# A change to a kernel

A Trainium2 kernel in Tile for eight cores. Each change is traced through the code before it is run; then its result is given, and at the end why.

## The inputs

From the reference program:

~~~python
D_MODEL = 1024
BATCH = 1
SEQ = 2048
DEPTH = 1
D_SSM = D_MODEL
SSM_HEAD_DIM = 64
SSM_HEADS = D_SSM // SSM_HEAD_DIM
SSM_GROUPS = 2
SSM_STATE = 128
CONV_WIDTH = 5
CHUNK = 128
D_XBC = D_SSM + 2 * SSM_GROUPS * SSM_STATE
ATTN_HEAD_DIM = 64
ATTN_HEADS = D_MODEL // ATTN_HEAD_DIM
ATTN_KV_HEADS = 4
D_ATTN = ATTN_HEADS * ATTN_HEAD_DIM
D_KV = ATTN_KV_HEADS * ATTN_HEAD_DIM
WINDOW = 128
BLOCK = 128
D_MIX = D_SSM + D_ATTN
D_FF = 4 * D_MODEL
EPS = 1e-6
IN_SIZES = (D_SSM, D_XBC, 2 * SSM_HEADS, D_ATTN, D_KV, D_KV)
D_IN = sum(IN_SIZES)
IN_OFFSETS = tuple(int(o) for o in np.cumsum(IN_SIZES)[:-1])
kernel_name = "hybrid_ssd_swa_encoder_layer"
_drawn_inputs = setup_float32
def setup_float32(seed: int = 0) -> dict:
    key = jax.random.key(0)
    ks = jax.random.split(key, 18)
    f32 = jnp.float32
    nrm = lambda k, shape, scale: jax.random.normal(k, shape, f32) * scale
    gain = lambda k, shape: 1.0 + 0.05 * jax.random.normal(k, shape, f32)
    dt0 = jnp.exp(jax.random.uniform(ks[5], (DEPTH, 2, SSM_HEADS), f32,
                                     jnp.log(1e-3), jnp.log(1e-1)))
    dt_bias = dt0 + jnp.log(-jnp.expm1(-dt0))
    a_log = jnp.log(jax.random.uniform(ks[6], (DEPTH, 2, SSM_HEADS), f32, 1.0, 16.0))
    return {
        "x": nrm(ks[0], (BATCH, SEQ, D_MODEL), 1.0),
        "norm_mix_pre": gain(ks[1], (DEPTH, D_MODEL)),
        "w_in": nrm(ks[2], (DEPTH, D_MODEL, D_IN), D_MODEL ** -0.5),
        "conv_w": nrm(ks[3], (DEPTH, CONV_WIDTH, D_XBC), CONV_WIDTH ** -0.5),
        "conv_b": nrm(ks[4], (DEPTH, D_XBC), 0.01),
        "dt_bias": dt_bias,
        "a_log": a_log,
        "d_skip": gain(ks[7], (DEPTH, SSM_HEADS)),
        "ssm_norm": gain(ks[8], (DEPTH, D_SSM)),
        "attn_sink": nrm(ks[9], (DEPTH, ATTN_HEADS), 0.5),
        "w_out": nrm(ks[10], (DEPTH, D_MIX, D_MODEL), D_MIX ** -0.5),
        "norm_mix_post": gain(ks[11], (DEPTH, D_MODEL)),
        "norm_mlp_pre": gain(ks[12], (DEPTH, D_MODEL)),
        "w_up": nrm(ks[13], (DEPTH, D_MODEL, D_FF), D_MODEL ** -0.5),
        "w_down": nrm(ks[14], (DEPTH, D_FF, D_MODEL), D_FF ** -0.5),
        "norm_mlp_post": gain(ks[15], (DEPTH, D_MODEL)),
    }
def setup_float32(seed=0):
    import zlib
    import numpy as np
    out = dict(_drawn_inputs(seed))
    spreads = {}
    factors = {'conv_b': 4.877, 'd_skip': 3.48, 'attn_sink': 8.0}
    for name, (base, spread) in spreads.items():
        noise = np.random.default_rng([zlib.crc32(name.encode()), seed]).standard_normal(out[name].shape)
        drawn = base * np.exp(spread * noise) if base else spread * noise
        out[name] = __import__('jax').numpy.asarray(drawn.astype(out[name].dtype))
    for name, factor in factors.items():
        out[name] = (out[name] * factor).astype(out[name].dtype)
    return out
def setup_inputs():
    return {k: jnp.asarray(v).astype(jnp.bfloat16) for k, v in setup_float32(0).items()}
~~~

## The kernel

This version passes the check below. Parts that the changes do not touch are left out, as marked.

~~~python
import numpy as np
import ml_dtypes
import concourse.bass as bass
import concourse.tile as tile
from concourse import mybir
from concourse.libnrt import PhysicalAddress, get_dma_mask_from_physical, logical_to_physical_core_id
AF = mybir.ActivationFunctionType
OP = mybir.AluOpType
BF = mybir.dt.bfloat16
FH = mybir.dt.float16
F32 = mybir.dt.float32
EPS = 1e-6
D = 1024
NH = 16
def input_shard_spec():
    return {}
def _consts():
    i = np.arange(128)
    le = (i[:, None] <= i[None, :]).astype(np.float64)
    ge = (i[:, None] >= i[None, :]).astype(np.float64)
    lt = (i[:, None] < i[None, :]).astype(np.float64)
    gt = (i[:, None] > i[None, :]).astype(np.float64)
# ... lines 23 to 41 left out
class Plan:
    def __init__(self, engines, slots):
        self.free = dict(engines)
        self.slots = {k: [[0.0] * n, 0] for k, n in slots.items()}
        self.steps = []
    def add(self, name, eng, dur, deps, fn, acq=(), rel=(), pri=50, at=0.0):
        self.steps.append(dict(name=name, eng=eng if isinstance(eng, tuple) else (eng,), dur=dur, deps=deps, fn=fn,
                               acq=acq, rel=rel, pri=pri, at=at))
        return name
    def run(self):
        end, held = {}, {}
        known = {st_["name"] for st_ in self.steps}
        left = sorted(self.steps, key=lambda st_: st_["pri"])
        order = []
        while left:
            best = None
            for st_ in left:
                if any(d not in end for d in st_["deps"]):
                    assert all(d in known for d in st_["deps"]), st_["deps"]
                    continue
                slot_t, ok = 0.0, True
                for tag, key in st_["acq"]:
                    ring, n = self.slots[tag]
                    v = ring[n % len(ring)]
                    if v is None:
                        ok = False
                        break
                    slot_t = max(slot_t, v + 0.1)
                if not ok:
                    continue
                for k, e in enumerate(st_["eng"]):
                    dep_t = max([st_["at"]] + [end[d][0] + (0.2 if end[d][1] != e else 0.06) for d in st_["deps"]])
                    dur = st_["dur"][k] if isinstance(st_["dur"], tuple) else st_["dur"]
                    start = max(self.free[e], dep_t, slot_t)
                    key = (round(start / 0.15), st_["pri"], start + dur)
                    if best is None or key < best[0]:
                        best = (key, start, dur, e, st_)
            assert best is not None, [st_["name"] for st_ in left]
            _, start, dur, e, st_ = best
            left.remove(st_)
            self.free[e] = start + dur
            end[st_["name"]] = (start + dur, e)
            for tag, key in st_["acq"]:
                ring, n = self.slots[tag]
                ring[n % len(ring)] = None
                held[key] = (tag, n % len(ring))
                self.slots[tag][1] = n + 1
            for key in st_["rel"]:
                tag, n = held.pop(key)
                self.slots[tag][0][n] = start + dur
            order.append((start, len(order), e, st_))
        for start, _, e, st_ in order:
            st_["fn"](e)
        return order
def kernel(tc, ins, outs):
    nc = tc.nc
    V, S, G, T = nc.vector, nc.scalar, nc.gpsimd, nc.tensor
# ... lines 99 to 105 left out
    wp = st.enter_context(tc.tile_pool(name="w", bufs=6))
    cp = st.enter_context(tc.tile_pool(name="const", bufs=1))
    ps = st.enter_context(tc.psum_pool(name="ps", bufs=8))
    NB = {"pj": 2, "s": 2, "pt": 2, "sd": 2}
    def psum(tag, shape, dt=F32, name="ps"):
        return ps.tile(shape, dt, name=name, tag=tag, bufs=NB[tag])
    def flat(ap):
        return ap.rearrange("p a b -> p (a b)")
    p_small = st.enter_context(tc.tile_pool(name="small", bufs=4))
    p1c = ExitStack()
    p1 = p1c.enter_context(tc.tile_pool(name="p1", bufs=1))
    p1r = p1c.enter_context(tc.tile_pool(name="p1r", bufs=2))
    wi, wo, wu, wd = ins["w_in"][0], ins["w_out"][0], ins["w_up"][0], ins["w_down"][0]
    def w_load(src, n, name, after=None):
        k = src.shape[0] // 128
        t = wp.tile([128, k, n], BF, name=name, tag="w")
        dm = nc.sync.dma_start(out=t[:], in_=src.rearrange("(c p) n -> p c n", p=128))
        if after is not None:
            tc.add_manual_dep(dm.ins, after.ins.name, mybir.DependencyInfo(mybir.DependencyClass.Sync, mybir.DependencyReason.DATA),
                              reason="weights behind the state exchange")
        return t
    hT = p1.tile([128, 8, 512], BF, name="hT")
    pid = nc.sync.partition_id()
    x = ins["x"]
    def k2tile(shape, name, dt=BF):
        return p1.tile(shape, dt, name=name, tag="k2", bufs=9)
    xt = [k2tile([128, D], f"x{j}") for j in range(4)]
    offs = [(pid * 256 + 1920) % 2048, pid * 256, pid * 256 + 128, (pid * 256 + 256) % 2048]
    vec = cp.tile([84, 128], BF, name="vec")
    nc.scalar.dma_start(out=vec[0:8, :], in_=ins["norm_mix_pre"][0].rearrange("(c p) -> c p", p=128))
    cb = cp.tile([128, 128], BF, name="cb")
# ... lines 137 to 140 left out
    flag = cp.tile([128, 20], F32, name="flag")
# ... lines 142 to 145 left out
    w_dt = cp.tile([128, 8, 32], BF, name="w_dt")
# ... lines 147 to 152 left out
    def bc_load(name, ap, n, dt=BF):
        t = cp.tile([128, n], dt, name=name)
        nc.sync.dma_start(out=t[:], in_=ap.partition_broadcast(128))
        return t
    dtb = bc_load("dtb", ins["dt_bias"][0].rearrange("a h -> (a h)"), 32)
    alg = bc_load("alg", ins["a_log"][0].rearrange("a h -> (a h)"), 32)
    ch = cp.tile([128, 640], FH, name="ch")
    nc.sync.dma_start(out=ch[:], in_=ch_d[:, :])
    gt_h, lt_h, le_h, ge_h, ones_h = (ch[:, 128 * i:128 * i + 128] for i in range(5))
    cbr = cp.tile([12, 128], BF, name="cbr")
    nc.sync.dma_start(out=cbr[:], in_=ins["conv_b"][0].rearrange("(c p) -> c p", p=128))
    dskb = cp.tile([128, 8], BF, name="dskb")
# ... lines 165 to 168 left out
    dist = cp.tile([128, 2, 384], BF, name="dist")
# ... lines 170 to 176 left out
    vecT = cp.tile([128, 84], F32, name="vecT")
    V.tensor_copy(vecT[:], vps[:])
    nmix, nssm, nmlp = vecT[:, 0:8], vecT[:, 68:76], vecT[:, 76:84]
    cwh = cp.tile([128, 60], F32, name="cwh")
    V.tensor_scalar(cwh[:], vecT[:, 8:68], 0.5, None, op0=OP.mult)
    def rstd_of(ss, name, scale=1.0 / D, eps=EPS, n=1):
        v = p_small.tile([128, n], F32, name=name + "v", tag="rs_v")
        V.tensor_scalar(v[:], ss, scale, eps, op0=OP.mult, op1=OP.add)
        r = p_small.tile([128, n], F32, name=name + "r", tag="rs_r")
        G.tensor_tensor(r[:], v[:], nhalf[:, 0:n], op=OP.pow)
        return r
    hts = [k2tile([128, D], f"h{j}") for j in range(4)]
    for pair in ((1, 2), (0, 3)):
        for j in pair:
            ss = p_small.tile([128, 1], F32, name=f"ss{j}", tag="ss")
            junk = p1r.tile([128, D], BF, name=f"junk{j}", tag="r2", bufs=3)
            if j in (1, 0):
                S.activation(junk[:], xt[j][:], AF.Square, accum_out=ss[:])
            else:
                V.scalar_tensor_tensor(junk[:], xt[j][:], 1.0, xt[j][:], op0=OP.mult, op1=OP.mult, accum_out=ss[:])
            r = rstd_of(ss[:], f"rx{j}")
            if j in (0, 3):
# ... lines 199 to 219 left out
    qT = p1.tile([128, 8, 256], BF, name="qT")
    def q_proj(i):
        pp = psum("pj", [128, 256], F32, f"qps{i}")
        for c in range(8):
            T.matmul(pp[:], w_q[i // 4][:, c, 128 * (i % 4):128 * (i % 4) + 128], hT[:, c, 128:384], start=c == 0, stop=c == 7)
        S.activation(qT[:, i, :], pp[:], AF.Copy, scale=flag[:, 4 + i:5 + i])
    for i in range(4):
        q_proj(i)
    u = p1.tile([128, 2, 32], F32, name="u")
    V.tensor_tensor(u[:], dps[:], dtb[:].unsqueeze(1).to_broadcast([128, 2, 32]), op=OP.add)
    au = p1.tile([128, 2, 32], F32, name="au")
# ... lines 231 to 233 left out
    dt = p1.tile([128, 2, 32], F32, name="dt")
    V.scalar_tensor_tensor(dt[:], u[:], 0.0, au[:], op0=OP.max, op1=OP.add)
    aexp = p1.tile([128, 32], F32, name="aexp")
    S.activation(aexp[:], alg[:], AF.Exp)
    dA0 = p1.tile([128, 2, 32], F32, name="dA0")
    V.scalar_tensor_tensor(dA0[:], dt[:], -1.0, aexp[:].unsqueeze(1).to_broadcast([128, 2, 32]), op0=OP.mult, op1=OP.mult)
    dA = p1.tile([128, 2, 32], FH, name="dA")
    V.tensor_scalar(dA[:], dA0[:], -60000.0, None, op0=OP.max)
    dAf = p1.tile([128, 2, 32], F32, name="dAf")
    V.tensor_copy(dAf[:], dA[:])
    nsnk = p1.tile([128, NH], F32, name="nsnk")
    V.tensor_scalar(nsnk[:], snk[:], -1.0, None, op0=OP.mult)
    dec = p1.tile([128, 2, 96], F32, name="dec")
# ... lines 247 to 254 left out
    wfb = p1.tile([128, 2, 32], F32, name="wfb")
    V.tensor_tensor(wfb[:], dec[:, :, 32:64], dt[:], op=OP.mult)
    mixT = cp.tile([128, 16, 256], BF, name="mixT")
    bcn = p1.tile([128, 4, 256], BF, name="bcn")
    xs = p1.tile([128, 8, 256], BF, name="xs")
    kT = p1.tile([128, 4, 512], BF, name="kT")
    vt = p1.tile([128, 4, 4, 65], BF, name="vt")
# ... lines 262 to 278 left out
    class Att:
        def __init__(self, c, g):
            self.c, self.g = c, g
            self.sp, self.sb, self.tp = {}, {}, {}
        def score(self, j):
            c, g, h = self.c, self.g, 4 * self.g + j
            if j == 0:
                self.nm = p1r.tile([128, 4], F32, name=f"nm{c}{g}", tag="nm")
                self.P = p1r.tile([128, 4, 384], BF, name=f"P{c}{g}", tag="P", bufs=2)
            hs = slice(64 * (h % 2), 64 * (h % 2) + 64)
            self.sp[j] = psum("s", [128, 384], F32, f"sp{c}{h}")
            T.matmul(self.sp[j][:], qT[hs, h // 2, 128 * c:128 * c + 128], kT[hs, g, 128 * c:128 * c + 384], start=True, stop=True)
        def prob(self, j):
            c, g, h = self.c, self.g, 4 * self.g + j
            slope = 2.0 ** (-8.0 * (h + 1) / NH)
            sb = p1r.tile([128, 384], F32, name=f"sb{c}{h}", tag="sb", bufs=2)
            V.tensor_tensor_reduce(sb[:], self.sp[j][:], dist[:, c, :], -slope, nsnk[:, h:h + 1], OP.add, OP.min, self.nm[:, j:j + 1])
            self.sb[j] = sb
        def expo(self, j):
            S.activation(self.P[:, j, :], self.sb[j][:], AF.Exp, bias=self.nm[:, j:j + 1], scale=-1.0)
        def sink_a(self):
            c, g = self.c, self.g
            self.es = p1r.tile([128, 4], F32, name=f"es{c}{g}", tag="es")
            V.tensor_tensor(self.es[:], self.nm[:], snk[:, 4 * g:4 * g + 4], op=OP.add)
        def sink_e(self):
            S.activation(self.es[:], self.es[:], AF.Exp)
        def turn_t(self, jj):
            c, g = self.c, self.g
            if jj == 0:
                self.PT = p1r.tile([128, 4, 3, 128], BF, name=f"PT{c}{g}", tag="PT", bufs=2)
            tp_ = psum("pt", [128, 2, 3, 128], BF, f"ptp{c}{g}{jj}")
            for j in range(2):
                for kb in range(3):
                    T.transpose(tp_[:, j, kb, :], self.P[:, 2 * jj + j, 128 * kb:128 * kb + 128], ident)
            self.tp[jj] = tp_
        def turn_c(self, jj, eng):
            tp_ = self.tp[jj]
            o, i_ = self.PT[:, 2 * jj:2 * jj + 2].rearrange("p a b c -> p (a b c)"), tp_[:].rearrange("p a b c -> p (a b c)")
            if eng is V:
                V.tensor_copy(o, i_)
            else:
                S.copy(o, i_)
        def av_t(self):
            c, g = self.c, self.g
            op_ = psum("pt", [128, 4, 65], F32, f"op{c}{g}")
            for j in range(4):
                for kb in range(3):
                    T.matmul(op_[:, j, :], self.PT[:, j, kb, :], vt[:, c + kb, g, :], start=kb == 0, stop=kb == 2)
            self.op = op_
        def av_v(self):
            c, g, op_ = self.c, self.g, self.op
            den = p1r.tile([128, 4], F32, name=f"den{c}{g}", tag="den")
            V.tensor_tensor(den[:], self.es[:], op_[:, :, 64], op=OP.add)
            V.reciprocal(den[:], den[:])
            self.ya = p1r.tile([128, 256], BF, name=f"ya{c}{g}", tag="ya")
            V.tensor_tensor(self.ya[:].rearrange("p (j d) -> p j d", j=4), op_[:, :, 0:64],
                            den[:].unsqueeze(2).to_broadcast([128, 4, 64]), op=OP.mult)
        def store_t(self):
            c, g = self.c, self.g
            yp = psum("pt", [128, 2, 128], BF, f"yap{c}{g}")
            for ct in range(2):
                T.transpose(yp[:, ct, :], self.ya[:, 128 * ct:128 * ct + 128], ident)
            self.yap = yp
        def store_c(self):
            c, g = self.c, self.g
            S.copy(mixT[:, 8 + 2 * g:10 + 2 * g, 128 * c:128 * c + 128], self.yap[:])
    def attention(c, gs):
        for g in gs:
            at = Att(c, g)
            for j in range(4):
                at.score(j)
                at.prob(j)
                at.expo(j)
            at.sink_a()
            at.sink_e()
            for jj in range(2):
                at.turn_t(jj)
                at.turn_c(jj, V if jj == 0 and g % 2 == 0 else S)
            at.av_t()
            at.av_v()
            at.store_t()
            at.store_c()
    diags = {}
    def diag_of(ct):
        dg = p1.tile([128, 5, 128], BF, name=f"diag{ct}", tag="diag", bufs=4)
        for tp in range(5):
            sc = cwh[:, tp * 12 + ct:tp * 12 + ct + 1]
            if tp == 4:
                S.activation(dg[:, tp, :], ident, AF.Copy, scale=sc)
            elif tp % 2 == 1:
                V.tensor_scalar(dg[:, tp, :], ident, sc, None, op0=OP.mult)
            else:
                G.tensor_scalar(dg[:, tp, :], ident, sc, 1.0, op0=OP.mult, op1=OP.mult)
        return dg
    def xbc(ct):
        if ct >= 8:
            w, o = w_bc, (ct - 8) * 128
        else:
            w, o = w_xs[ct // 4], (ct % 4) * 128
        dg = diag_of(ct)
        pp = psum("pj", [128, 260], F32, f"xbc{ct}")
        for c in range(8):
            T.matmul(pp[:], w[:, c, o:o + 128], hT[:, c, 126:386], start=c == 0, stop=c == 7)
        xb = p1r.tile([128, 260], BF, name=f"xb{ct}", tag="xb", bufs=3)
        if ct % 2 == 0:
            V.tensor_copy(xb[:], pp[:])
        else:
            S.copy(xb[:], pp[:])
        cps = psum("sd", [128, 256], F32, f"cps{ct}")
        for tp in range(5):
            T.matmul(cps[:], dg[:, tp, :], xb[:, tp:tp + 256], start=tp == 0, stop=False)
        T.matmul(cps[:], cbr[:], ident[0:12, ct:ct + 1].to_broadcast([12, 256]), start=False, stop=True)
        th = p1r.tile([128, 256], BF, name=f"th{ct}", tag="th", bufs=2)
        S.activation(th[:], cps[:], AF.Tanh)
        dst = bcn[:, ct - 8, :] if ct >= 8 else xs[:, ct, :]
        V.scalar_tensor_tensor(dst, th[:], 1.0, cps[:], op0=OP.add, op1=OP.mult)
    L = p1.tile([128, 2, 16, 128], BF, name="L")
    def decay_mats(c):
        for h0 in range(0, 16, 4):
            rf = p1r.tile([128, 4, 128], FH, name=f"rf{c}{h0}", tag="rf", bufs=2)
            rb = p1r.tile([128, 4, 128], FH, name=f"rb{c}{h0}", tag="rb", bufs=2)
# ... lines 400 to 411 left out
    dskf = p1.tile([128, 8], F32, name="dskf")
    V.tensor_copy(dskf[:], dskb[:])
    snd = p1.tile([128, 8, 264], BF, name="snd", tag="snd")
    s0 = p1.tile([128, 2, 1024], BF, name="s0")
    sndv = snd[:, :, 0:256].rearrange("p r (d f) -> p r d f", d=2)
    CBm, Bt = [], []
# ... lines 418 to 421 left out
    for c in range(2):
# ... lines 423 to 426 left out
        bt = p1.tile([128, 256], BF, name=f"bt{c}")
# ... lines 428 to 432 left out
        cbm = p1.tile([128, 2, 2, 128], BF, name=f"cbm{c}")
# ... lines 434 to 436 left out
    X = [k2tile([128, NH, 64], f"X{c}") for c in range(2)]
    XW = [[k2tile([128, NH, 64], f"xw{d}{c}") for d in range(2)] for c in range(2)]
    XF = [[k2tile([128, NH, 64], f"x{d}{c}") for d in range(2)] for c in range(2)]
    def xmul(eng, out, c, g, coef):
        hh = slice(8 * g, 8 * g + 8)
        eng.tensor_tensor(out[:, hh, :], X[c][:, hh, :], coef[:, hh].unsqueeze(2).to_broadcast([128, 8, 64]), op=OP.mult)
    ydiag, Ms, yz, sq, off_mm = {}, {}, {}, {}, {}
    def decay_mul(c, g, eng):
        for q in range(2):
            h0 = 8 * g + 4 * q
            Mf = p1r.tile([128, 4, 128], BF, name=f"Mf{c}{h0}", tag="Mf", bufs=2)
            Mb = p1r.tile([128, 4, 128], BF, name=f"Mb{c}{h0}", tag="Mb", bufs=2)
            for d, M in ((0, Mf), (1, Mb)):
                mi = eng.tensor_tensor(M[:], L[:, c, h0:h0 + 4, :], CBm[c][:, d, g, :].unsqueeze(1).to_broadcast([128, 4, 128]), op=OP.mult)
                if eng is G and c:
                    tc.add_manual_dep(mi.ins, off_mm[0, 0, 0, "s"].ins.name,
                                      mybir.DependencyInfo(mybir.DependencyClass.NoSync, mybir.DependencyReason.DATA),
                                      reason="behind the state exchange")
            Ms[c, g, q] = (Mf, Mb)
    for g in range(2):
        if g == 1:
            decay_mul(0, 0, G)
# ... lines 459 to 474 left out
        for d in range(2):
# ... lines 476 to 481 left out
            tm = p1r.tile([128, 8, 64], F32, name=f"stm{d}{g}", tag="pt", bufs=1)
            V.tensor_tensor(tm[:], fa[:],
                            dec[:, second, 64 + 16 * d + 8 * g:64 + 16 * d + 8 * g + 8].unsqueeze(2).to_broadcast([128, 8, 64]),
                            op=OP.mult)
            V.tensor_tensor(sndv[:, 4 * g:4 * g + 4, d, :], tm[:].rearrange("p (r a) b -> p r (a b)", a=2),
                            fb[:].rearrange("p (r a) b -> p r (a b)", a=2), op=OP.add)
    dprod = p1.tile([128, 2, 16], F32, name="dprod")
# ... lines 489 to 497 left out
    dskd = p1.tile([128, 8, 128], BF, name="dskd")
    for ct in range(8):
        S.activation(dskd[:, ct, :], ident, AF.Copy, scale=dskf[:, ct:ct + 1])
    rcv = p1.tile([128, 8, 264], BF, name="rcv")
# ... lines 502 to 506 left out
    ret = p1.tile([128, 8, 2, 2, 64], BF, name="ret", tag="snd")
    rv = rcv[:, :, 0:256].rearrange("p r (d a f) -> p r d a f", d=2, a=2)
    rdt = p1.tile([128, 8, 4], F32, name="rdt")
    rd = rdt[:].rearrange("p r (d a) -> p r d a", d=2)
    rcv2 = p1.tile([128, 8, 256], BF, name="rcv2")
    pv = rcv2[:].rearrange("p r (d f) -> p r d f", d=2)
    def scan():
        G.memset(ret[:, 0, 0], 0.0)
        G.memset(ret[:, 7, 1], 0.0)
        V.tensor_tensor(rdt[:], rcv[:, :, 256:260], rcv[:, :, 260:264], op=OP.add)
        for i in range(7):
            for d in range(2):
                r, to = (i, i + 1) if d == 0 else (7 - i, 6 - i)
                if i == 0:
                    V.tensor_copy(ret[:, to, d], rv[:, r, d])
                else:
                    for a in range(2):
                        V.scalar_tensor_tensor(ret[:, to, d, a], ret[:, r, d, a], rd[:, r, d, a:a + 1], rv[:, r, d, a],
                                               op0=OP.mult, op1=OP.add)
    def exchange_back():
        with tc.collective(replica_groups=grp, shared_outs=[rcv2[:]], sems=1) as cc:
            (sem,) = cc.sems
            cc.remote_dma_broadcast_einops(rcv2[:], ret[:].rearrange("p r d a f -> p r (d a f)"), remote_sem=sem,
                                           rearrange="R p S f -> S p R f")
            cc.wait_inc(sem, 16, acquire=[rcv2[:]])
    eoff = p1.tile([128, 2, 32], F32, name="eoff")
    for d in range(2):
        first, second = (0, 1) if d == 0 else (1, 0)
        dd = slice(16 * d, 16 * d + 16)
        V.tensor_copy(eoff[:, first, dd], dec[:, first, dd])
        V.tensor_tensor(eoff[:, second, dd], dec[:, second, dd], dec[:, first, 64 + 16 * d:80 + 16 * d], op=OP.mult)
    zg = [p1.tile([128, D], BF, name=f"zg{t}") for t in range(2)]
    zp = {}
    def gate_mm(t, i, q):
        if q == 0:
            zp[t, i] = psum("pj", [128, 512], F32, f"zps{t}{i}")
        for c in (2 * q, 2 * q + 1):
            T.matmul(zp[t, i][:], hT[:, c, 128 + 128 * t:256 + 128 * t], w_z[i][:, c, :], start=c == 0, stop=c == 7)
    def gate_tanh(t, i):
        zp[t, i, "th"] = th = p1r.tile([128, 512], BF, name=f"zth{t}{i}", tag="yc", bufs=2)
        S.activation(th[:], zp[t, i][:], AF.Tanh, scale=0.5)
    def gate_mul(t, i):
        V.scalar_tensor_tensor(zg[t][:, 512 * i:512 * i + 512], zp[t, i, "th"][:], 1.0, zp[t, i][:], op0=OP.add, op1=OP.mult)
    def state_mm(c, g, d, state, tag="s"):
        op_ = psum(tag, [128, 8, 64], F32, f"yo{c}{g}{d}")
        op_mm = T.matmul(flat(op_[:]), bcn[:, 2 + g, 128 * c:128 * c + 128], state, start=True, stop=True)
        off_mm[c, g, d, tag] = op_mm
        return op_
    def state_scale(c, g, d, op_, decay):
        t = p1r.tile([128, 8, 64], BF, name=f"yt{c}{g}{d}", tag=f"yt{d}", bufs=2 - d)
        V.tensor_tensor(t[:], op_[:], decay[:, c, 16 * d + 8 * g:16 * d + 8 * g + 8].unsqueeze(2).to_broadcast([128, 8, 64]), op=OP.mult)
        return t
    def state_acc(c, g, t, last):
        T.matmul(flat(ydiag[c, g][:]), ident, flat(t[:]), start=False, stop=last)
    def ssd_diag(c, g, q):
        sl = slice(128 * c, 128 * c + 128)
        if q == 0:
            ydiag[c, g] = psum("sd", [128, 8, 64], F32, f"yp{c}{g}")
        yp = ydiag[c, g]
        Mf, Mb = Ms[c, g, q]
        for j in range(4):
            h = 8 * g + 4 * q + j
            if j % 2 == 0:
                T.matmul(flat(yp[:, 4 * q + j:4 * q + j + 2, :]), xs[:, h // 2, sl], dskd[:, h // 2, :], start=(q == 0 and j == 0), stop=False)
            T.matmul(yp[:, 4 * q + j, :], Mf[:, j, :], XF[c][0][:, h, :], start=False, stop=False)
            T.matmul(yp[:, 4 * q + j, :], Mb[:, j, :], XF[c][1][:, h, :], start=False, stop=False)
    def local_mm(c, g, tag):
        d = 0 if c == 1 else 1
        return state_mm(c, g, d, s0[:, d, 512 * g:512 * g + 512], tag)
    def gated_v(c, g):
        if g == 0:
            sq[c] = p_small.tile([128, 2], F32, name=f"yss2{c}", tag="ss2")
            yz[c] = p1r.tile([128, NH, 64], BF, name=f"yz{c}", tag="r2", bufs=3)
        hh = slice(8 * g, 8 * g + 8)
        V.tensor_tensor(yz[c][:, hh, :], ydiag[c, g][:], zg[c][:].rearrange("p (h d) -> p h d", d=64)[:, hh, :], op=OP.mult)
    def gated_s(c, g):
        hh = slice(8 * g, 8 * g + 8)
        junk = p1r.tile([128, 512], BF, name=f"yjunk{c}{g}", tag="yc", bufs=2)
        S.activation(junk[:], flat(yz[c][:, hh, :]), AF.Square, accum_out=sq[c][:, g:g + 1])
    def ssd_rstd(c):
        ss = p_small.tile([128, 1], F32, name=f"yss{c}", tag="ss")
        V.tensor_tensor(ss[:], sq[c][:, 0:1], sq[c][:, 1:2], op=OP.add)
        return rstd_of(ss[:], f"ry{c}", scale=1.0 / D, eps=4 * EPS)
    yns, ysps = {}, {}
    def ssd_yn(c, r):
        yns[c] = p1r.tile([128, D], BF, name=f"yn{c}", tag="r2", bufs=3)
        V.tensor_scalar(yns[c][:], flat(yz[c][:]), r[:], None, op0=OP.mult)
    def ssd_ysp(c, tag):
        ysps[c] = psum(tag, [128, 8, 128], BF, f"ysp{c}")
        for ct in range(8):
            T.transpose(ysps[c][:, ct, :], yns[c][:, 128 * ct:128 * ct + 128], ident)
    def ssd_mix(c, k):
        cs = slice(4 * k, 4 * k + 4)
        V.tensor_tensor(mixT[:, cs, 128 * c:128 * c + 128], ysps[c][:, cs], nssm[:, cs].unsqueeze(2).to_broadcast([128, 4, 128]), op=OP.mult)
    x1 = [cp.tile([128, D], F32, name=f"x1_{t}") for t in range(2)]
    h2T = cp.tile([128, 8, 256], BF, name="h2T")
    def post_a(t, halves, wb, nm):
        ss2 = p_small.tile([128, 2], F32, name=f"{nm}ss{t}", tag="ss2")
        pws = []
        for i in range(2):
            jk = cp.tile([128, 512], BF, name=f"{nm}jk{t}{i}", tag="h2")
            S.activation(jk[:], halves[i][:], AF.Square, accum_out=ss2[:, i:i + 1])
            pw = cp.tile([128, 512], F32, name=f"{nm}pw{t}{i}", tag="pw", bufs=2)
            V.tensor_tensor(pw[:], halves[i][:], wb[:, 512 * i:512 * i + 512], op=OP.mult)
            pws.append(pw)
        ss = p_small.tile([128, 1], F32, name=f"{nm}s{t}", tag="ss")
        V.tensor_tensor(ss[:], ss2[:, 0:1], ss2[:, 1:2], op=OP.add)
        return pws, rstd_of(ss[:], f"{nm}r{t}")
    def post_b(pr, resid, out_t):
        pws, r = pr
        for i in range(2):
            s = slice(512 * i, 512 * i + 512)
            V.scalar_tensor_tensor(out_t[:, s], pws[i][:], r[:], resid[:, s], op0=OP.mult, op1=OP.add)
    def post(t, halves, wb, resid, out_t, nm):
        post_b(post_a(t, halves, wb, nm), resid, out_t)
    mx = {}
    def mix_part(t, n, i):
        if t not in mx:
            mx[t] = [psum("pj", [128, 512], F32, f"mx{t}{i_}") for i_ in range(2)]
        T.matmul(mx[t][i][:], mixT[:, (n + 8) % 16, 128 * t:128 * t + 128], w_o[n // 4][:, n % 4, 512 * i:512 * i + 512], start=n == 0, stop=n == 15)
    pst = {}
    def post_sq(t, i):
        if i == 0:
            pst[t, "ss2"] = p_small.tile([128, 2], F32, name=f"mxss{t}", tag="ss2")
        jk = cp.tile([128, 512], BF, name=f"mxjk{t}{i}", tag="h2")
        S.activation(jk[:], mx[t][i][:], AF.Square, accum_out=pst[t, "ss2"][:, i:i + 1])
    def post_pw(t, i):
        pst[t, i] = cp.tile([128, 512], F32, name=f"mxpw{t}{i}", tag="pw", bufs=2)
        V.tensor_tensor(pst[t, i][:], mx[t][i][:], wpost[:, 512 * i:512 * i + 512], op=OP.mult)
    def post_r(t):
        ss = p_small.tile([128, 1], F32, name=f"mxs{t}", tag="ss")
        V.tensor_tensor(ss[:], pst[t, "ss2"][:, 0:1], pst[t, "ss2"][:, 1:2], op=OP.add)
        pst[t, "r"] = rstd_of(ss[:], f"mxr{t}")
    def post_x(t):
        for i in range(2):
            s = slice(512 * i, 512 * i + 512)
            V.scalar_tensor_tensor(x1[t][:, s], pst[t, i][:], pst[t, "r"][:], xres[1 + t][:, s], op0=OP.mult, op1=OP.add)
    def h2_sq(t):
        ss2 = p_small.tile([128, 2], F32, name=f"h2ss{t}", tag="ss2")
        for i in range(2):
            jk = cp.tile([128, 512], BF, name=f"h2jk{t}{i}", tag="h2")
            S.activation(jk[:], x1[t][:, 512 * i:512 * i + 512], AF.Square, accum_out=ss2[:, i:i + 1])
        return ss2
    def h2_rstd(t, ss2):
        ss = p_small.tile([128, 1], F32, name=f"h2s{t}", tag="ss")
        V.tensor_tensor(ss[:], ss2[:, 0:1], ss2[:, 1:2], op=OP.add)
        return rstd_of(ss[:], f"h2r{t}")
    def h2_mul(t, r):
        h2 = cp.tile([128, D], BF, name=f"h2_{t}", tag="h2")
        V.tensor_scalar(h2[:], x1[t][:], r[:], None, op0=OP.mult)
        return h2
    def h2_turn(t, i, h2):
        hp = psum("pt", [128, 4, 128], BF, f"h2p{t}{i}")
        for ct in range(4):
            T.transpose(hp[:, ct, :], h2[:, 512 * i + 128 * ct:512 * i + 128 * ct + 128], ident)
        return hp
    def h2_copy(t, i, hp, e):
        tk = slice(128 * t, 128 * t + 128)
        cs = slice(4 * i, 4 * i + 4)
        if e == "V":
            V.tensor_tensor(h2T[:, cs, tk], hp[:], nmlp[:, cs].unsqueeze(2).to_broadcast([128, 4, 128]), op=OP.mult)
        else:
            for ct in range(4):
                S.activation(h2T[:, 4 * i + ct, tk], hp[:, ct, :], AF.Copy, scale=nmlp[:, 4 * i + ct:4 * i + ct + 1])
    wpost = k2tile([128, D], "wpost")
    late = [nc.sync.dma_start(out=wpost[:], in_=ins["norm_mix_post"][0].partition_broadcast(128))]
    xres = [None, k2tile([128, D], "xr1"), k2tile([128, D], "xr2")]
    for j in (1, 2):
        late.append(nc.sync.dma_start(out=xres[j][:], in_=x[0, bass.ds(offs[j], 128), :]))
    ET = mybir.EngineType
    ENG = {"V": V, "S": S, "G": G, "T": T}
    pl = Plan({"T": 86.0, "V": 88.0, "S": 88.0, "G": 90.5},
              {"pj": 2, "s": 2, "pt": 2, "sd": 2, "sb": 2, "P": 2, "PT": 2, "yt0": 2, "yt1": 1, "yc": 2, "M": 2, "h2": 1, "pw": 2,
               "nm": 2, "es": 2, "den": 2, "ya": 2})
    box = {}
    def keep(key, fn):
        def go(e):
            box[key] = fn(e)
        return go
    at = [Att(1, g) for g in range(4)]
# ... lines 687 to 704 left out
    for t in range(2):
        for i in range(2):
            p = 20 if t == 0 else 27
            prev = []
            for q in range(4):
                prev = [pl.add(f"zm{t}{i}{q}", "T", 0.53, prev + ([f"zm{(2 * t + i - 1) // 2}{(i + 1) % 2}0"] if q == 0 and (t or i) else []),
                               lambda e, t=t, i=i, q=q: gate_mm(t, i, q), acq=[("pj", f"zps{t}{i}")] if q == 0 else [], pri=p)]
            pl.add(f"zt{t}{i}", "S", 0.48, prev, lambda e, t=t, i=i: gate_tanh(t, i), acq=[("yc", f"zth{t}{i}")], pri=p)
            pl.add(f"zz{t}{i}", "V", 0.6, [f"zt{t}{i}"], lambda e, t=t, i=i: gate_mul(t, i), rel=[f"zps{t}{i}", f"zth{t}{i}"], pri=p - 15 if t == 0 else p)
    pl.add("scan", "V", 5.0, ["zz00"], lambda e: scan(), pri=1, at=93.4)
    pl.add("back", "G", 0.3, ["scan", "M01"], lambda e: exchange_back(), pri=1)
    pl.add("here", "G", 2.2, ["back"], lambda e: None, pri=1)
    first = {}
    for c in range(2):
        for g in range(2):
            p = 22 + g if c == 0 else 41 + g
            if (c, g) != (0, 0):
                pre = {(0, 1): ["dg001"], (1, 0): ["om000", "dg011"], (1, 1): ["M10", "dg101"]}[c, g]
                pl.add(f"M{c}{g}", "G", 4.5, pre, lambda e, c=c, g=g: decay_mul(c, g, G), pri=p)
            for q in range(2):
                pl.add(f"dg{c}{g}{q}", "T", 0.4, ([f"M{c}{g}"] if (c, g) != (0, 0) else []) + ([f"dg{c}{g}0"] if q else []) + ([f"dg{c}00"] if g and not q else []),
                       lambda e, c=c, g=g, q=q: ssd_diag(c, g, q), acq=[("sd", f"yp{c}{g}")] if q == 0 else [], pri=p, at=90.2 if c == 0 else 0.0)
            d = 0 if c == 1 else 1
            pl.add(f"lm{c}{g}", "T", 0.26, [f"dg{c}{g}1"], keep(f"lm{c}{g}", lambda e, c=c, g=g: local_mm(c, g, "s")), acq=[("s", f"lo{c}{g}")], pri=p)
            pl.add(f"ls{c}{g}", "V", 0.6, [f"lm{c}{g}"], keep(f"ls{c}{g}", lambda e, c=c, g=g, d=d: state_scale(c, g, d, box[f"lm{c}{g}"], dec)),
                   acq=[(f"yt{d}", f"lt{c}{g}")], rel=[f"lo{c}{g}"], pri=p)
            pl.add(f"la{c}{g}", "T", 0.26, [f"ls{c}{g}"], lambda e, c=c, g=g: state_acc(c, g, box[f"ls{c}{g}"], False), rel=[f"lt{c}{g}"], pri=p)
            p = 2 if c == 0 else 43
# ... lines 733 to 749 left out
    for t in range(2):
# ... lines 751 to 769 left out
        for i in range(2):
            pl.add(f"ht{t}{i}", "T", 0.26, [f"ho{t}"], keep(f"ht{t}{i}", lambda e, t=t, i=i: h2_turn(t, i, box[f"ho{t}"])),
                   acq=[("pt", f"hq{t}{i}")], rel=[f"h2{t}"] if i else [], pri=p)
            pl.add(f"hc{t}{i}", ("V", "S"), (0.6, 1.0), [f"ht{t}{i}"], lambda e, t=t, i=i: h2_copy(t, i, box[f"ht{t}{i}"], e), rel=[f"hq{t}{i}"], pri=p)
    with tc.manual_schedule(engines={ET.PE, ET.DVE, ET.Activation}):
        pl.run()
    for dm in late:
        tc.add_manual_dep(dm.ins, off_mm[0, 0, 1, "s"].ins.name, mybir.DependencyInfo(mybir.DependencyClass.Sync, mybir.DependencyReason.DATA),
                          reason="loads behind the state exchange")
    p1c.close()
    p2 = st.enter_context(tc.tile_pool(name="p2", bufs=1, reuse_waits="tile"))
    fT = p2.tile([128, 32, 256], BF, name="fT")
    w_u = [w_load(wu[:, 512 * i:512 * i + 512], 512, f"w_u{i}", off_mm[0, 0, 1, "s"] if i == 0 else None) for i in range(8)]
    w_d = []
    for i in range(8):
        t = p2.tile([128, 4, D], BF, name=f"w_d{i}")
        nc.sync.dma_start(out=t[:], in_=wd[512 * i:512 * i + 512, :].rearrange("(c p) n -> p c n", p=128))
        w_d.append(t)
    wmlp = p2.tile([128, D], BF, name="wmlp")
    nc.sync.dma_start(out=wmlp[:], in_=ins["norm_mlp_post"][0].partition_broadcast(128))
    def up(f, tk, n):
        pp = psum(("sd", "s")[f % 2], [128, 2, n], F32, f"up{f}_{tk.start}")
        for a in range(2):
            ff = 2 * f + a
            for c in range(8):
                T.matmul(pp[:, a, :], w_u[ff // 4][:, c, 128 * (ff % 4):128 * (ff % 4) + 128], h2T[:, c, tk], start=c == 0, stop=c == 7)
        rl = p2.tile([128, 2, n], F32, name=f"rl{f}_{tk.start}", tag="rl", bufs=3)
        S.activation(rl[:], pp[:], AF.Relu)
        V.tensor_tensor(fT[:, 2 * f:2 * f + 2, tk], rl[:], pp[:], op=OP.mult)
    NS = 8
    for tk in (slice(0, 128), slice(128, 256)):
        for f in range(NS):
            up(f, tk, 128)
    for f in range(NS, 16):
        up(f, slice(0, 256), 256)
    dst = outs[0][0].rearrange("(r t p) f -> t p r f", r=8, t=2)
    every = [p2.tile([128, 7, D], BF, name=f"every{t}") for t in range(2)]
# ... lines 807 to 812 left out
            def phys(r):
                return logical_to_physical_core_id(arm.logical - rank + r, arm.node_id_4)
# ... lines 815 to 825 left out
    with tc.collective(replica_groups=grp, shared_outs=[every[0][:], every[1][:]], sems=4) as cc:
        for t in range(2):
            tk = slice(128 * t, 128 * t + 128)
            halves = []
            for i in range(2):
                pp = psum("pj" if t == 0 else "pt", [128, 512], F32, f"dn{t}{i}")
                for k in range(32):
                    T.matmul(pp[:], fT[:, k, tk], w_d[k // 4][:, k % 4, 512 * i:512 * i + 512], start=k == 0, stop=k == 31)
                halves.append(pp)
            yo = p2.tile([128, D], BF, name=f"yo{t}", tag="yo")
            post(t, halves, wmlp, x1[t], yo, "dn")
# ... lines 837 to 843 left out
~~~

## The check

Each version is built for the chip and then run in the instruction-level simulator with its race detector on. The run must end, and the outputs must be finite and agree with the reference within bounds. A version can fail by a data race, a semaphore race, a deadlock, NaN or inf, wrong values, a read of memory that it has not written, or a refusal by the build. The simulator fills memory that was never written with NaN and refuses most reads of bytes that still belong to an earlier tile. Tile gives a tile its slot at its first write; tiles of one tag take their slots in the order in which the code first writes them, while other ready work may be reordered; a deadlock over slots is found when the kernel is built. The race detector takes semaphore waits and drains, with what follows from them, as order. Queue order serves between TensorE's matmuls and transposes, except in the row-tile case below; on another engine it does not order a compute instruction's write after an earlier compute instruction's read, whatever the distance. It also counts as data races, when nothing orders them, two engines on one PSUM bank and 32-partition quadrant, reads included; two matmuls from different row tiles of one tiling mode into one bank and quadrant; and two Pool instructions in which different Q7 cores both read or both write the same 16 partitions, the cores being counted from each operand's start partition. A wait on an engine's compute instruction covers its earlier compute instructions. Most reads of SBUF or PSUM bytes last written under another tensor's name are refused, padding included.

## Change 1, to the kernel above

~~~diff
--- before.py
+++ after.py
@@ -116,13 +116,12 @@
     p1 = p1c.enter_context(tc.tile_pool(name="p1", bufs=1))
     p1r = p1c.enter_context(tc.tile_pool(name="p1r", bufs=2))
     wi, wo, wu, wd = ins["w_in"][0], ins["w_out"][0], ins["w_up"][0], ins["w_down"][0]
-    def w_load(src, n, name, after=None):
+    def w_load(src, n, name, late=None):
         k = src.shape[0] // 128
         t = wp.tile([128, k, n], BF, name=name, tag="w")
         dm = nc.sync.dma_start(out=t[:], in_=src.rearrange("(c p) n -> p c n", p=128))
-        if after is not None:
-            tc.add_manual_dep(dm.ins, after.ins.name, mybir.DependencyInfo(mybir.DependencyClass.Sync, mybir.DependencyReason.DATA),
-                              reason="weights behind the state exchange")
+        if late is not None:
+            late.append(dm)
         return t
     hT = p1.tile([128, 8, 512], BF, name="hT")
     pid = nc.sync.partition_id()
@@ -189,7 +188,7 @@
     for pair in ((1, 2), (0, 3)):
         for j in pair:
             ss = p_small.tile([128, 1], F32, name=f"ss{j}", tag="ss")
-            junk = p1r.tile([128, D], BF, name=f"junk{j}", tag="r2", bufs=3)
+            junk = p1r.tile([128, D], BF, name=f"junk{j}", tag="r2", bufs=2)
             if j in (1, 0):
                 S.activation(junk[:], xt[j][:], AF.Square, accum_out=ss[:])
             else:
@@ -441,21 +440,17 @@
         hh = slice(8 * g, 8 * g + 8)
         eng.tensor_tensor(out[:, hh, :], X[c][:, hh, :], coef[:, hh].unsqueeze(2).to_broadcast([128, 8, 64]), op=OP.mult)
     ydiag, Ms, yz, sq, off_mm = {}, {}, {}, {}, {}
-    def decay_mul(c, g, eng):
-        for q in range(2):
-            h0 = 8 * g + 4 * q
-            Mf = p1r.tile([128, 4, 128], BF, name=f"Mf{c}{h0}", tag="Mf", bufs=2)
-            Mb = p1r.tile([128, 4, 128], BF, name=f"Mb{c}{h0}", tag="Mb", bufs=2)
-            for d, M in ((0, Mf), (1, Mb)):
-                mi = eng.tensor_tensor(M[:], L[:, c, h0:h0 + 4, :], CBm[c][:, d, g, :].unsqueeze(1).to_broadcast([128, 4, 128]), op=OP.mult)
-                if eng is G and c:
-                    tc.add_manual_dep(mi.ins, off_mm[0, 0, 0, "s"].ins.name,
-                                      mybir.DependencyInfo(mybir.DependencyClass.NoSync, mybir.DependencyReason.DATA),
-                                      reason="behind the state exchange")
-            Ms[c, g, q] = (Mf, Mb)
+    def decay_mul(c, g, q, eng):
+        h0 = 8 * g + 4 * q
+        Mf = p1r.tile([128, 4, 128], BF, name=f"Mf{c}{h0}", tag="Mf", bufs=2)
+        Mb = p1r.tile([128, 4, 128], BF, name=f"Mb{c}{h0}", tag="Mb", bufs=2)
+        for d, M in ((0, Mf), (1, Mb)):
+            eng.tensor_tensor(M[:], L[:, c, h0:h0 + 4, :], CBm[c][:, d, g, :].unsqueeze(1).to_broadcast([128, 4, 128]), op=OP.mult)
+        Ms[c, g, q] = (Mf, Mb)
     for g in range(2):
         if g == 1:
-            decay_mul(0, 0, G)
+            for q in range(2):
+                decay_mul(0, 0, q, G)
         xbc(4 * g)
         xbc(4 * g + 1)
         attention(0, [2 * g])
@@ -483,7 +478,7 @@
             V.tensor_tensor(tm[:], fa[:],
                             dec[:, second, 64 + 16 * d + 8 * g:64 + 16 * d + 8 * g + 8].unsqueeze(2).to_broadcast([128, 8, 64]),
                             op=OP.mult)
-            V.tensor_tensor(sndv[:, 4 * g:4 * g + 4, d, :], tm[:].rearrange("p (r a) b -> p r (a b)", a=2),
+            snd_last = V.tensor_tensor(sndv[:, 4 * g:4 * g + 4, d, :], tm[:].rearrange("p (r a) b -> p r (a b)", a=2),
                             fb[:].rearrange("p (r a) b -> p r (a b)", a=2), op=OP.add)
     dprod = p1.tile([128, 2, 16], F32, name="dprod")
     V.tensor_tensor(flat(dprod[:]), dec[:, 0, 64:96], dec[:, 1, 64:96], op=OP.mult)
@@ -535,7 +530,7 @@
         dd = slice(16 * d, 16 * d + 16)
         V.tensor_copy(eoff[:, first, dd], dec[:, first, dd])
         V.tensor_tensor(eoff[:, second, dd], dec[:, second, dd], dec[:, first, 64 + 16 * d:80 + 16 * d], op=OP.mult)
-    zg = [p1.tile([128, D], BF, name=f"zg{t}") for t in range(2)]
+    zg = [k2tile([128, D], f"zg{t}") for t in range(2)]
     zp = {}
     def gate_mm(t, i, q):
         if q == 0:
@@ -576,7 +571,7 @@
     def gated_v(c, g):
         if g == 0:
             sq[c] = p_small.tile([128, 2], F32, name=f"yss2{c}", tag="ss2")
-            yz[c] = p1r.tile([128, NH, 64], BF, name=f"yz{c}", tag="r2", bufs=3)
+            yz[c] = p1r.tile([128, NH, 64], BF, name=f"yz{c}", tag="r2", bufs=2)
         hh = slice(8 * g, 8 * g + 8)
         V.tensor_tensor(yz[c][:, hh, :], ydiag[c, g][:], zg[c][:].rearrange("p (h d) -> p h d", d=64)[:, hh, :], op=OP.mult)
     def gated_s(c, g):
@@ -589,7 +584,7 @@
         return rstd_of(ss[:], f"ry{c}", scale=1.0 / D, eps=4 * EPS)
     yns, ysps = {}, {}
     def ssd_yn(c, r):
-        yns[c] = p1r.tile([128, D], BF, name=f"yn{c}", tag="r2", bufs=3)
+        yns[c] = p1r.tile([128, D], BF, name=f"yn{c}", tag="r2", bufs=2)
         V.tensor_scalar(yns[c][:], flat(yz[c][:]), r[:], None, op0=OP.mult)
     def ssd_ysp(c, tag):
         ysps[c] = psum(tag, [128, 8, 128], BF, f"ysp{c}")
@@ -600,6 +595,8 @@
         V.tensor_tensor(mixT[:, cs, 128 * c:128 * c + 128], ysps[c][:, cs], nssm[:, cs].unsqueeze(2).to_broadcast([128, 4, 128]), op=OP.mult)
     x1 = [cp.tile([128, D], F32, name=f"x1_{t}") for t in range(2)]
     h2T = cp.tile([128, 8, 256], BF, name="h2T")
+    NS = 8
+    fE = cp.tile([128, 2 * NS, 128], BF, name="fE")
     def post_a(t, halves, wb, nm):
         ss2 = p_small.tile([128, 2], F32, name=f"{nm}ss{t}", tag="ss2")
         pws = []
@@ -632,7 +629,7 @@
         S.activation(jk[:], mx[t][i][:], AF.Square, accum_out=pst[t, "ss2"][:, i:i + 1])
     def post_pw(t, i):
         pst[t, i] = cp.tile([128, 512], F32, name=f"mxpw{t}{i}", tag="pw", bufs=2)
-        V.tensor_tensor(pst[t, i][:], mx[t][i][:], wpost[:, 512 * i:512 * i + 512], op=OP.mult)
+        V.tensor_tensor(pst[t, i][:], mx[t][i][:], xres[0][:, 512 * i:512 * i + 512], op=OP.mult)
     def post_r(t):
         ss = p_small.tile([128, 1], F32, name=f"mxs{t}", tag="ss")
         V.tensor_tensor(ss[:], pst[t, "ss2"][:, 0:1], pst[t, "ss2"][:, 1:2], op=OP.add)
@@ -668,16 +665,19 @@
         else:
             for ct in range(4):
                 S.activation(h2T[:, 4 * i + ct, tk], hp[:, ct, :], AF.Copy, scale=nmlp[:, 4 * i + ct:4 * i + ct + 1])
-    wpost = k2tile([128, D], "wpost")
-    late = [nc.sync.dma_start(out=wpost[:], in_=ins["norm_mix_post"][0].partition_broadcast(128))]
-    xres = [None, k2tile([128, D], "xr1"), k2tile([128, D], "xr2")]
-    for j in (1, 2):
-        late.append(nc.sync.dma_start(out=xres[j][:], in_=x[0, bass.ds(offs[j], 128), :]))
+    xres, late = [None, None, None], []
+    def load_late():
+        xres[0] = k2tile([128, D], "wpost")
+        late.append(nc.sync.dma_start(out=xres[0][:], in_=ins["norm_mix_post"][0].partition_broadcast(128)))
+        for j in (1, 2):
+            xres[j] = k2tile([128, D], f"xr{j}")
+            late.append(nc.sync.dma_start(out=xres[j][:], in_=x[0, bass.ds(offs[j], 128), :]))
+        w_u.extend(w_load(wu[:, 512 * i:512 * i + 512], 512, f"w_u{i}", late if i == 0 else None) for i in range(4))
     ET = mybir.EngineType
     ENG = {"V": V, "S": S, "G": G, "T": T}
-    pl = Plan({"T": 86.0, "V": 88.0, "S": 88.0, "G": 90.5},
+    pl = Plan({"T": 86.0, "V": 88.0, "S": 88.0, "G": 90.5, "D": 90.0},
               {"pj": 2, "s": 2, "pt": 2, "sd": 2, "sb": 2, "P": 2, "PT": 2, "yt0": 2, "yt1": 1, "yc": 2, "M": 2, "h2": 1, "pw": 2,
-               "nm": 2, "es": 2, "den": 2, "ya": 2})
+               "rle": 2, "nm": 2, "es": 2, "den": 2, "ya": 2})
     box = {}
     def keep(key, fn):
         def go(e):
@@ -712,18 +712,21 @@
             pl.add(f"zt{t}{i}", "S", 0.48, prev, lambda e, t=t, i=i: gate_tanh(t, i), acq=[("yc", f"zth{t}{i}")], pri=p)
             pl.add(f"zz{t}{i}", "V", 0.6, [f"zt{t}{i}"], lambda e, t=t, i=i: gate_mul(t, i), rel=[f"zps{t}{i}", f"zth{t}{i}"], pri=p - 15 if t == 0 else p)
     pl.add("scan", "V", 5.0, ["zz00"], lambda e: scan(), pri=1, at=93.4)
-    pl.add("back", "G", 0.3, ["scan", "M01"], lambda e: exchange_back(), pri=1)
+    pl.add("back", "G", 0.3, ["scan", "M011"], lambda e: exchange_back(), pri=1)
     pl.add("here", "G", 2.2, ["back"], lambda e: None, pri=1)
-    first = {}
+    for q in range(2):
+        pl.add(f"M00{q}", "G", 0.0, [], lambda e: None, acq=[("M", f"Mt00{q}")], pri=0, at=-100.0)
     for c in range(2):
         for g in range(2):
             p = 22 + g if c == 0 else 41 + g
             if (c, g) != (0, 0):
-                pre = {(0, 1): ["dg001"], (1, 0): ["om000", "dg011"], (1, 1): ["M10", "dg101"]}[c, g]
-                pl.add(f"M{c}{g}", "G", 4.5, pre, lambda e, c=c, g=g: decay_mul(c, g, G), pri=p)
+                pre = {(0, 1): ["dg000"], (1, 0): ["back", "dg010"], (1, 1): ["rp0", "dg100"]}[c, g]
+                for q in range(2):
+                    pl.add(f"M{c}{g}{q}", ("V", "G"), (0.68, 2.22), pre + ([f"M{c}{g}0"] if q else []), lambda e, c=c, g=g, q=q: decay_mul(c, g, q, ENG[e]),
+                           acq=[("M", f"Mt{c}{g}{q}")], pri=p)
             for q in range(2):
-                pl.add(f"dg{c}{g}{q}", "T", 0.4, ([f"M{c}{g}"] if (c, g) != (0, 0) else []) + ([f"dg{c}{g}0"] if q else []) + ([f"dg{c}00"] if g and not q else []),
-                       lambda e, c=c, g=g, q=q: ssd_diag(c, g, q), acq=[("sd", f"yp{c}{g}")] if q == 0 else [], pri=p, at=90.2 if c == 0 else 0.0)
+                pl.add(f"dg{c}{g}{q}", "T", 0.4, ([f"M{c}{g}{q}"] if (c, g) != (0, 0) else []) + ([f"dg{c}{g}0"] if q else []) + ([f"dg{c}00"] if g and not q else []),
+                       lambda e, c=c, g=g, q=q: ssd_diag(c, g, q), acq=[("sd", f"yp{c}{g}")] if q == 0 else [], rel=[f"Mt{c}{g}{q}"], pri=p, at=90.2 if c == 0 else 0.0)
             d = 0 if c == 1 else 1
             pl.add(f"lm{c}{g}", "T", 0.26, [f"dg{c}{g}1"], keep(f"lm{c}{g}", lambda e, c=c, g=g: local_mm(c, g, "s")), acq=[("s", f"lo{c}{g}")], pri=p)
             pl.add(f"ls{c}{g}", "V", 0.6, [f"lm{c}{g}"], keep(f"ls{c}{g}", lambda e, c=c, g=g, d=d: state_scale(c, g, d, box[f"lm{c}{g}"], dec)),
@@ -771,7 +774,29 @@
             pl.add(f"ht{t}{i}", "T", 0.26, [f"ho{t}"], keep(f"ht{t}{i}", lambda e, t=t, i=i: h2_turn(t, i, box[f"ho{t}"])),
                    acq=[("pt", f"hq{t}{i}")], rel=[f"h2{t}"] if i else [], pri=p)
             pl.add(f"hc{t}{i}", ("V", "S"), (0.6, 1.0), [f"ht{t}{i}"], lambda e, t=t, i=i: h2_copy(t, i, box[f"ht{t}{i}"], e), rel=[f"hq{t}{i}"], pri=p)
-    with tc.manual_schedule(engines={ET.PE, ET.DVE, ET.Activation}):
+    upp = {}
+    def up_mm(f, q):
+        if q == 0:
+            upp[f] = psum(("sd", "s")[f % 2], [128, 2, 128], F32, f"up{f}_0")
+        a, ff = q // 2, 2 * f + q // 2
+        for c in range(4 * (q % 2), 4 * (q % 2) + 4):
+            T.matmul(upp[f][:, a, :], w_u[ff // 4][:, c, 128 * (ff % 4):128 * (ff % 4) + 128], h2T[:, c, 0:128], start=c == 0, stop=c == 7)
+    def up_relu(f):
+        upp[f, "r"] = cp.tile([128, 2, 128], F32, name=f"rle{f}", tag="rle", bufs=2)
+        S.activation(upp[f, "r"][:], upp[f][:], AF.Relu)
+    def up_sq(f):
+        V.tensor_tensor(fE[:, 2 * f:2 * f + 2, :], upp[f, "r"][:], upp[f][:], op=OP.mult)
+    w_u = []
+    pl.add("late", "D", 0.1, ["om001", "zz11"], lambda e: load_late(), pri=0)
+    for f in range(NS):
+        prev = ["late", "hc00", "hc01", f"gz1{1 - f % 2}" if f < 2 else f"uq{f - 2}"]
+        prev.append("om111" if f % 2 else "gz11")
+        for q in range(4):
+            prev = [pl.add(f"up{f}{q}", "T", 0.265, prev, lambda e, f=f, q=q: up_mm(f, q), acq=[(("sd", "s")[f % 2], f"upp{f}")] if q == 0 else [],
+                           pri=70 + f, at=0.0 if f < 4 else (135.0 if f < 6 else 138.5))]
+        pl.add(f"ur{f}", "S", 0.26, prev, lambda e, f=f: up_relu(f), acq=[("rle", f"rl{f}")], pri=70 + f)
+        pl.add(f"uq{f}", "V", 0.34, [f"ur{f}"], lambda e, f=f: up_sq(f), rel=[f"upp{f}", f"rl{f}"], pri=70 + f)
+    with tc.manual_schedule(engines={ET.PE, ET.DVE, ET.Activation, ET.Pool}):
         pl.run()
     for dm in late:
         tc.add_manual_dep(dm.ins, off_mm[0, 0, 1, "s"].ins.name, mybir.DependencyInfo(mybir.DependencyClass.Sync, mybir.DependencyReason.DATA),
@@ -779,7 +804,7 @@
     p1c.close()
     p2 = st.enter_context(tc.tile_pool(name="p2", bufs=1, reuse_waits="tile"))
     fT = p2.tile([128, 32, 256], BF, name="fT")
-    w_u = [w_load(wu[:, 512 * i:512 * i + 512], 512, f"w_u{i}", off_mm[0, 0, 1, "s"] if i == 0 else None) for i in range(8)]
+    w_u += [w_load(wu[:, 512 * i:512 * i + 512], 512, f"w_u{i}") for i in range(4, 8)]
     w_d = []
     for i in range(8):
         t = p2.tile([128, 4, D], BF, name=f"w_d{i}")
@@ -796,10 +821,8 @@
         rl = p2.tile([128, 2, n], F32, name=f"rl{f}_{tk.start}", tag="rl", bufs=3)
         S.activation(rl[:], pp[:], AF.Relu)
         V.tensor_tensor(fT[:, 2 * f:2 * f + 2, tk], rl[:], pp[:], op=OP.mult)
-    NS = 8
-    for tk in (slice(0, 128), slice(128, 256)):
-        for f in range(NS):
-            up(f, tk, 128)
+    for f in range(NS):
+        up(f, slice(128, 256), 128)
     for f in range(NS, 16):
         up(f, slice(0, 256), 256)
     dst = outs[0][0].rearrange("(r t p) f -> t p r f", r=8, t=2)
@@ -830,7 +853,7 @@
             for i in range(2):
                 pp = psum("pj" if t == 0 else "pt", [128, 512], F32, f"dn{t}{i}")
                 for k in range(32):
-                    T.matmul(pp[:], fT[:, k, tk], w_d[k // 4][:, k % 4, 512 * i:512 * i + 512], start=k == 0, stop=k == 31)
+                    T.matmul(pp[:], fE[:, k, :] if t == 0 and k < 2 * NS else fT[:, k, tk], w_d[k // 4][:, k % 4, 512 * i:512 * i + 512], start=k == 0, stop=k == 31)
                 halves.append(pp)
             yo = p2.tile([128, D], BF, name=f"yo{t}", tag="yo")
             post(t, halves, wmlp, x1[t], yo, "dn")
~~~

### Trace

1. The hunks in order.
   - `w_load` appends its DMA to `late`.
   - Tag `r2` goes from 3 to 2 bufs.
   - `decay_mul` takes `q` and an engine, and its manual dependency goes.
   - `snd_last` is named.
   - `zg` moves from two own p1 tiles to `k2`.
   - `fE` [128,16,128] bf16 and tag `rle` are new in `cp`.
   - `wpost`, `xr1` and `xr2` load inside the plan, with `w_u0..3`.
   - `M` steps become half steps with slots, on V or G.
   - `up_mm`, `up_relu` and `up_sq` enter the plan.
   - Pool joins `manual_schedule`.
   - The t=0 down projection reads `fE` for k<16.

2. Space. `fE` takes 16·128·2 = 4096 B per partition and `rle` takes 2·1024 = 2048 B, 6144 B in all. Leaving are `zg`, 2·2048 = 4096 B, and one `r2` slot, 2048 B, again 6144 B. The total does not grow while p1 is open. After `p1c.close()` the lasting tiles are 6144 B larger, but p1's removed bytes no longer help there; that later total cannot be formed from the page.

3. `k2`, 9 slots. The tiles are x0–3, h0–3, X0–1, four XW, four XF, then zg0, zg1, wpost, xr1, xr2. Late in the kernel the live ones are four XF, two zg, wpost, xr1 and xr2, exactly 9. X and XW have their last readers before the plan (XF products, state matmuls). Is a slot asked for before those end? zg is written in `zz..`, and `late` depends on `zz11`, so both zg come first. The five newcomers correspond to the five slots beside the four XF, so nothing must wait on its own consumer.

4. Is `xres[0]` still None when `post_pw` runs? `late` waits for `om001` and `zz11` at pri 0 on its own engine "D". `post_pw(0, i)` follows all the mix parts of its own half i of t=0, which follow yn0 and hence the c=0 state matmuls. `zz11` lies far earlier, since all gate tiles pass through `pj` before `mx`. `x[...]` and `norm_mix_post` have the right shapes. The dependency on `off_mm[0,0,1,"s"]` names an instruction emitted before these DMAs, so it points backwards.

5. `Mf`/`Mb`, 2 bufs each. `decay_mul(0,0,0..1)` fills both. `M010` needs `dg000` and slot 0, released by `rel=["Mt000"]`; `M011` needs `M010` and `dg001`'s release. `back` needs `M011`, then `M100` needs `back`, so first writes come as 000, 001, 010, 011, 100. The 101/110 order is whatever the plan picks, and slots are counted in that same order. The `fn`s run in selection order, so each write is emitted after the read it replaces. V or G as writer is legal: L and CBm are SBUF bf16.

6. A bookkeeping question: does `held.pop("Mt000")` run before `M000` has acquired? `dg000` does not depend on `M000`. `M000` has `at=-100` but `self.free["G"]` is 90.5, so its start is 90.5, bucket 603; `dg000` may start at 90.2, bucket 601. It turns on T being busy at 90.2. The four `zm00` and four `zm01` steps at pri 20 take 8·0.53 plus 0.06 gaps from 86, to about 90.66, with attention steps between. That puts T past bucket 602 or nearly, where `M000` at pri 0 wins. Not fully closed, as the attention priorities are left out.

7. `r2` with 2 slots, unmodelled in `Plan`. The tiles are yz0, yz1, yn0, yn1. In the order yz0, yz1, yn0, the write of yn0 would need the slot of yz0, which yn0 itself reads: a deadlock at build. In the order yz0, yn0, yz1, yn1 all fits. Which comes? `yp10` needs the `sd` slot that gz00 releases. From there the path is dg100, dg101, lm10, ls10, la10, and two remote terms through V at priorities in the forties, about 3 µs or more before gz10. Meanwhile gz01, its square, the rstd and yn0 carry priorities of at most 4, near 2.6 µs. yn0 appears first, by a small margin; the deciding steps are left out.

8. Weights, tag `w`, 6 slots. Four w_o are live late, so w_u0 and w_u1 take the two others, and w_u2 and w_u3 wait for w_o0 and w_o1. `up4` reads `w_u[2]`. Could T hold `up40` before the t=1 mix parts n=0..3 that free w_o0? Those read attention parts (`(n + 8) % 16`) and need only `pj`, freed by the t=0 post steps before h2. `up` waits for `hc00`, `hc01` and gz11 (om111 for odd f), has priority 70+f, and f=4..5 is held to `at=135.0`. The mix parts should be emitted first.

9. PSUM for the early up steps. Even f uses `sd`, odd f uses `s`, 2·128·4 = 1024 B, within one bank. f=0: a=0 then a=1, each c=0..7 with `start` at c=0; group a=0 is complete before a=1 clears the bits, so its sums survive, as the Trainium skill's PSUM page says only bits are cleared. f=7 uses ff=14,15, `w_u[3]`. `acq` and `rel` follow both tags, and `up_sq` takes one PSUM and one SBUF input.

10. Who writes what the down projection reads? t=0, k=0..15: `fE` from `up_sq` f=0..7. t=0, k=16..31: `fT` from `up(f, slice(0,256))`. t=1, k<16: `fT[:, k, 128:256]` from `up(f, slice(128,256))`. No unwritten half is read. `w_u` is 4+4 entries in order.

11. Pool under manual order. The memsets in `scan` wait for the `snd` slot, whose sends were issued before the plan. `back` comes after scan and `M011`; later pow steps follow. Each G instruction depends on things emitted earlier, so program order contains no loop. All Pool operands start at partition 0, so cores stay on their own rows.

12. Weighing. Data flow and values close. The riskiest new accesses are the `r2` slot of yn0 (deadlock if gz10 is emitted first) and w_u2 behind w_o0. The first rests on the low priority numbers of the chain to yn0 and `acq=[("sd", ...)]`, the second on `at=135.0`. Both seem to hold, so a pass is expected, with deadlock the chief alternative.

Verdict before the run: it passes the check (chance of passing: 68 in 100).

### Result

The version passed the check.

## Why change 1 passed

A near version deadlocked:

~~~text
concourse.bass_interp.DeadlockException: Deadlock detected!
Tile zps10_1388 (needed by I-1389, InstMatmult from kernel.py::539) is waiting for a slot of tag 'pj' of pool 'ps' (bufs=2); all of that tag's slots are held by zps00_1331, zps01_1336.
If the tiles on a line above must be live at the same time, raise bufs= for their tag or give some of them another tag.
Core 0, ins I-1316, InstDMACopy from kernel.py::669 deadlocked waiting for instruction I-1515, InstMatmult from kernel.py::547 to complete in instruction I-1316
Core 0, ins I-1319, InstDMACopy from kernel.py::672 deadlocked waiting for instruction I-1515, InstMatmult from kernel.py::547 to complete in instruction I-1319
[cut]
~~~

From that version to this one (the hunks that bear on the fault; one other is left out):

~~~diff
--- before.py
+++ after.py
@@ -666,12 +666,15 @@
             for ct in range(4):
                 S.activation(h2T[:, 4 * i + ct, tk], hp[:, ct, :], AF.Copy, scale=nmlp[:, 4 * i + ct:4 * i + ct + 1])
-    wpost = k2tile([128, D], "wpost")
-    late = [nc.sync.dma_start(out=wpost[:], in_=ins["norm_mix_post"][0].partition_broadcast(128))]
-    xres = [None, k2tile([128, D], "xr1"), k2tile([128, D], "xr2")]
-    for j in (1, 2):
-        late.append(nc.sync.dma_start(out=xres[j][:], in_=x[0, bass.ds(offs[j], 128), :]))
+    xres, late = [None, None, None], []
+    def load_late():
+        xres[0] = k2tile([128, D], "wpost")
+        late.append(nc.sync.dma_start(out=xres[0][:], in_=ins["norm_mix_post"][0].partition_broadcast(128)))
+        for j in (1, 2):
+            xres[j] = k2tile([128, D], f"xr{j}")
+            late.append(nc.sync.dma_start(out=xres[j][:], in_=x[0, bass.ds(offs[j], 128), :]))
+        w_u.extend(w_load(wu[:, 512 * i:512 * i + 512], 512, f"w_u{i}", late if i == 0 else None) for i in range(4))
     ET = mybir.EngineType
     ENG = {"V": V, "S": S, "G": G, "T": T}
-    pl = Plan({"T": 86.0, "V": 88.0, "S": 88.0, "G": 90.5},
+    pl = Plan({"T": 86.0, "V": 88.0, "S": 88.0, "G": 90.5, "D": 90.0},
               {"pj": 2, "s": 2, "pt": 2, "sd": 2, "sb": 2, "P": 2, "PT": 2, "yt0": 2, "yt1": 1, "yc": 2, "M": 2, "h2": 1, "pw": 2,
                "rle": 2, "nm": 2, "es": 2, "den": 2, "ya": 2})
@@ -784,7 +787,8 @@
     def up_sq(f):
         V.tensor_tensor(fE[:, 2 * f:2 * f + 2, :], upp[f, "r"][:], upp[f][:], op=OP.mult)
-    w_u = [w_load(wu[:, 512 * i:512 * i + 512], 512, f"w_u{i}", late if i == 0 else None) for i in range(4)]
+    w_u = []
+    pl.add("late", "D", 0.1, ["om001", "zz11"], lambda e: load_late(), pri=0)
     for f in range(NS):
-        prev = ["hc00", "hc01", f"gz1{1 - f % 2}" if f < 2 else f"uq{f - 2}"]
+        prev = ["late", "hc00", "hc01", f"gz1{1 - f % 2}" if f < 2 else f"uq{f - 2}"]
         prev.append("om111" if f % 2 else "gz11")
         for q in range(4):
~~~

The tight place is tag "k2" with `bufs=9`. The change puts `zg` there beside `wpost`, `xr1` and `xr2`. The deciding rule is Tile's: tiles of one tag are first written in code order.

In the near version the three loads stood before `pl.run()`, so their tiles preceded both `zg` tiles. Those loads also wait, through the loop over `late`, for `off_mm[0, 0, 1, "s"]`. `gate_mul` could then not write `zg`, so zps00 and zps01 were not released. The message shows the outcome: zps10 has no 'pj' slot, because zps00 and zps01 hold both, and two DMA copies wait for matmul I-1515, whose line 547 is the matmul of `state_mm`. That `zg` is what holds back `gate_mul` follows from the code; the printed part of the message has no line for "k2". TensorE's order is manual, and I-1515 is emitted after the waiting gate matmul I-1389, so it sits behind it. The copies wait for the matmul, the matmul for a 'pj' slot, and the slot for `zg`.

Here `pl.add("late", "D", 0.1, ["om001", "zz11"], ...)` emits the loads after the gate products, so `zg` comes first. The kernel before change 1 also had early loads, but each `zg` had its own p1 tile, so no shared slot tied them.

On a chip. No chip run of this version is shown, and a pass in the simulator leaves that open.

The trace in hindsight. The forecast was right. Step 3 decided it: with `late` depending on `zz11`, "both zg come first", and the nine live tiles recount (4+2+1+2). The near run bears it out. No step's conclusion is false, but the figure in step 6 is off. Step 12 nevertheless ranked the `r2` slot and w_u2 as riskiest, while the near version broke in "k2".

Steps 4, 7 and 8 rested partly on left-out lines about `om001`, the chain to yn0 and the mix steps. Step 6's 90.66 charges a 0.06 gap between all eight gate steps. `zm010` depends only on `zm000`, so the two chains interleave and hide most of the gaps, and alone they would end near 90.4, in bucket 602. There `dg000` could still win, so the left-out attention steps on T decide. The pass settles, for the simulator, that `Mt000` was acquired before its release, that yn0 found its slot and that w_u2 did not block.

To carry over. When a tile moves into a shared tag, list the first writes of that tag in code order, and check that no earlier one waits, through a manual dependency, on work that itself waits for the moved tile's own producer.
